# A change to a kernel

A Trainium2 kernel in Tile for eight cores. Each change is traced through the code before it is run; then its result is given, and at the end why.

## The inputs

From the reference program:

~~~python
D_MODEL = 1024
BATCH = 1
SEQ = 4096
DEPTH = 1
CHUNK = 64
N_LEFT_CHUNKS = 8
BAND = (N_LEFT_CHUNKS + 1) * CHUNK
MIX_WIDTH = D_MODEL
ATTN_WIDTH = MIX_WIDTH // 2
HEAD_DIM = 64
N_HEADS = ATTN_WIDTH // HEAD_DIM
REL_CLIP = 256
POOL_WIDTH = MIX_WIDTH - ATTN_WIDTH
POOL_WINDOWS = (2, 4, 8, 16)
N_POOL_GROUPS = len(POOL_WINDOWS)
POOL_GROUP = POOL_WIDTH // N_POOL_GROUPS
IN_WIDTH = 3 * ATTN_WIDTH + POOL_WIDTH + MIX_WIDTH
EPS = 1e-6
NEG_INF = -1e30
kernel_name = "hybrid_chunk_attn_pool_block"
_drawn_inputs = setup_float32
def setup_float32(seed: int = 0) -> dict:
    key = jax.random.key(0)
    ks = jax.random.split(key, 12)
    f32 = jnp.float32
    x = jax.random.normal(ks[0], (BATCH, SEQ, D_MODEL), f32)
    c = jax.random.normal(ks[1], (BATCH, D_MODEL), f32)
    norm_g = 1.0 + 0.02 * jax.random.normal(ks[2], (DEPTH, D_MODEL), f32)
    w_ada = 0.5 * D_MODEL ** -0.5 * jax.random.normal(ks[3], (DEPTH, D_MODEL, 3 * D_MODEL), f32)
    b_ada = 0.02 * jax.random.normal(ks[4], (DEPTH, 3 * D_MODEL), f32)
    w_in = D_MODEL ** -0.5 * jax.random.normal(ks[5], (DEPTH, D_MODEL, IN_WIDTH), f32)
    q_norm_g = 1.0 + 0.02 * jax.random.normal(ks[6], (DEPTH, HEAD_DIM), f32)
    k_norm_g = 1.0 + 0.02 * jax.random.normal(ks[7], (DEPTH, HEAD_DIM), f32)
    rel_bias = 0.5 * jax.random.normal(ks[8], (DEPTH, N_HEADS, 2 * REL_CLIP + 1), f32)
    w_pool = POOL_GROUP ** -0.5 * jax.random.normal(ks[9], (DEPTH, N_POOL_GROUPS, POOL_GROUP, POOL_GROUP), f32)
    pool_scale = 1.0 + 0.02 * jax.random.normal(ks[10], (DEPTH, POOL_WIDTH), f32)
    w_out = MIX_WIDTH ** -0.5 * jax.random.normal(ks[11], (DEPTH, MIX_WIDTH, D_MODEL), f32)
    return {"x": x, "c": c, "norm_g": norm_g, "w_ada": w_ada, "b_ada": b_ada,
            "w_in": w_in, "q_norm_g": q_norm_g, "k_norm_g": k_norm_g,
            "rel_bias": rel_bias, "w_pool": w_pool, "pool_scale": pool_scale,
            "w_out": w_out}
def setup_float32(seed=0):
    import zlib
    import numpy as np
    out = dict(_drawn_inputs(seed))
    spreads = {}
    factors = {'norm_g': 7.117,
     'b_ada': 3.612,
     'q_norm_g': 8.0,
     'k_norm_g': 8.0,
     'rel_bias': 6.399,
     'pool_scale': 8.0}
    for name, (base, spread) in spreads.items():
        noise = np.random.default_rng([zlib.crc32(name.encode()), seed]).standard_normal(out[name].shape)
        drawn = base * np.exp(spread * noise) if base else spread * noise
        out[name] = __import__('jax').numpy.asarray(drawn.astype(out[name].dtype))
    for name, factor in factors.items():
        out[name] = (out[name] * factor).astype(out[name].dtype)
    return out
def setup_inputs():
    return {k: jnp.asarray(v).astype(jnp.bfloat16) for k, v in setup_float32(0).items()}
~~~

## The kernel

This version passes the check below.

~~~python
import ml_dtypes
import numpy as np
import concourse.bass as bass
from concourse import mybir
from concourse.libnrt import (
    PhysicalAddress,
    get_dma_mask_from_physical,
    logical_to_physical_core_id,
)
from concourse.masks import make_identity
BF = mybir.dt.bfloat16
F32 = mybir.dt.float32
ACT = mybir.ActivationFunctionType
ALU = mybir.AluOpType
AX = mybir.AxisListType
POOL = mybir.EngineType.Pool
SP = mybir.EngineType.SP
N_ARMS = 512
WINDOWS = (2, 4, 8, 16)
EPS = 1e-6
MASKED = -1e30
def input_shard_spec():
    every = ("core_a", "core_b", "hbm")
    return {
        "x": (None, every, None),
        "w_ada": (None, None, every),
        "b_ada": (None, every),
    }
def _band_tables():
    s = np.arange(128)[:, None]
    t = np.arange(128)[None, :]
    t16 = np.arange(16)[None, :]
    body = np.zeros((128, 4, 128), np.float32)
    first = np.zeros((128, 4, 128), np.float32)
    prev = np.zeros((128, 4, 16), np.float32)
    for g, w in enumerate(WINDOWS):
        inside = (s <= t) & (s > t - w)
        body[:, g] = inside / w - (s == t)
        first[:, g] = inside / np.minimum(t + 1, w) - (s == t)
        prev[:, g] = ((s - 128) > (t16 - w)) / w
    flat = lambda a: a.reshape(128, -1)
    ordinary = np.concatenate([flat(body), flat(prev), np.zeros((128, 2))], axis=1)
    rank0 = np.concatenate(
        [flat(first), flat(prev) * 0, np.full((128, 2), MASKED)], axis=1
    )
    per_rank = np.stack([rank0] + [ordinary] * 7)
    return per_rank.astype(ml_dtypes.bfloat16), ordinary.astype(ml_dtypes.bfloat16)
def _targets(arm):
    rank = arm.logical % 8
    base = arm.logical - rank
    phys = [
        logical_to_physical_core_id(base + r, arm.node_id_4 & 1, trn_type="TRN2")
        for r in range(8)
    ]
    return rank, phys
def _engines(phys, src, dst):
    return get_dma_mask_from_physical(phys[src], phys[dst])
def kernel(tc, ins, outs):
    nc = tc.nc
    out = outs[0]
    x, w_in, w_out = ins["x"], ins["w_in"], ins["w_out"]
    per_rank_np, ordinary_np = _band_tables()
    per_rank_tab = nc.inline_tensor(per_rank_np, name="band_first")
    ordinary_tab = nc.inline_tensor(ordinary_np, name="band_rest")
    gate_dram = nc.dram_tensor("gate_row", [8, 128], F32)
    ext_dram = nc.dram_tensor("bias_ext", [8, 768], BF)
    arm_phys = [logical_to_physical_core_id(r, 0, trn_type="TRN2") for r in range(8)]
    into0 = sum(bin(_engines(arm_phys, r, 0)).count("1") for r in range(1, 8))
    from contextlib import ExitStack
    with ExitStack() as es:
        cst = es.enter_context(tc.tile_pool(name="cst", bufs=1))
        big = es.enter_context(tc.tile_pool(name="big", bufs=1))
        wk = es.enter_context(tc.tile_pool(name="wk", bufs=2))
        sm = es.enter_context(tc.tile_pool(name="sm", bufs=4))
        att = es.enter_context(tc.tile_pool(name="att", bufs=3))
        ps = es.enter_context(tc.psum_pool(name="ps", bufs=1))
        def bank(b, shape=(128, 512), dt=F32):
            return ps.tile(list(shape), dt, name=f"bank{b}", offset=2048 * b)
        PV, ASIDE = 5, 18
        fil_banks = [4, 6, 7]
        later, pending, holder = [], set(), [0]
        def flush():
            pending.clear()
            while later:
                later.pop(0)()
        def filt(only=(4, 6, 7), keep=False):
            b = next(b for b in fil_banks if b in only)
            fil_banks.remove(b)
            if not keep:
                fil_banks.append(b)
            if b in pending:
                flush()
            holder[0] = b
            return bank(b)
        ident = cst.tile([128, 128], BF, name="ident")
        ident_f = cst.tile([24, 24], F32, name="ident_f")
        flip = cst.tile([128, 128], BF, name="flip")
        warm = cst.tile([128, 512], BF, name="warm")
        c_rows = cst.tile([8, 128], BF, name="c_rows")
        g_rows = cst.tile([8, 128], BF, name="g_rows")
        stage = cst.tile([8, 128], BF, name="stage")
        cz = cst.tile([128, 8, 9], BF, name="cz")
        gcol = cst.tile([128, 8], F32, name="gcol")
        flag = cst.tile([128, 1], F32, name="flag")
        cols = cst.tile([128, 8], F32, name="cols")
        wada = cst.tile([128, 8, 384], BF, name="wada", tag="wg")
        bada = cst.tile([3, 128], BF, name="bada")
        modrow = cst.tile([3, 128], F32, name="modrow")
        every = cst.tile([24, 128], F32, name="every")
        eps_t = cst.tile([128, 1], F32, name="eps_t")
        modc = cst.tile([128, 16], F32, name="modc")
        G = cst.tile([128, 8], F32, name="G")
        qg = cst.tile([128, 1], F32, name="qg")
        bandF = cst.tile([128, 578], BF, name="bandF")
        bandR = cst.tile([128, 578], BF, name="bandR")
        ext = cst.tile([8, 768], BF, name="ext")
        rb = cst.tile([8, 513], BF, name="rb")
        wpool = cst.tile([128, 4, 128], BF, name="wpool")
        xt = big.tile([128, 4, 1024], BF, name="xt")
        hT = big.tile([128, 8, 512], BF, name="hT")
        win = big.tile([128, 8, 3072], BF, name="win", tag="win")
        wout = big.tile([128, 8, 1024], BF, name="wout")
        kvo = big.tile([128, 2, 4, 512], BF, name="kvo")
        kvh = big.tile([128, 2, 4, 512], BF, name="kvh")
        qz = big.tile([128, 4, 2, 512], BF, name="qz")
        szT = big.tile([128, 8, 512], BF, name="szT")
        u = big.tile([128, 4, 512], BF, name="u")
        uh = big.tile([128, 512], BF, name="uh")
        yT = big.tile([128, 8, 512], BF, name="yT")
        bias = big.tile([128, 8, 640], BF, name="bias")
        kTo, vo = kvo[:, 0], kvo[:, 1]
        kTh, vh = kvh[:, 0], kvh[:, 1]
        es.enter_context(tc.manual_schedule())
        nc.scalar.dma_start(out=c_rows[:], in_=ins["c"][0].rearrange("(a p) -> a p", p=128))
        def load_wada(k, n):
            nc.sync.dma_start(out=wada[:, k:k + n, :], in_=ins["w_ada"][0, k * 128:(k + n) * 128].rearrange("(k p) c -> p k c", p=128))
        load_wada(0, 4)
        def load_x(i):
            nc.sync.dma_start(out=xt[:, i, :], in_=x[0, i * 128:(i + 1) * 128, :])
        for i in range(3):
            load_x(i)
        load_wada(4, 2)
        load_wada(6, 2)
        load_x(3)
        def load_win(c0, k, n, w=512):
            nc.sync.dma_start(
                out=win[:, k:k + n, c0:c0 + w],
                in_=w_in[0, k * 128:(k + n) * 128, c0:c0 + w].rearrange("(k p) c -> p k c", p=128),
            )
        load_win(512, 0, 2)
        load_win(512, 2, 2)
        nc.vector.memset(warm[:], 0.0)
        nc.vector.memset(eps_t[:], EPS)
        nc.vector.memset(cz[:], 0.0)
        nc.vector.memset(uh[:], 0.0)
        warm_act = sm.tile([128, 1], F32, name="ss")
        nc.scalar.activation(out=warm_act[:], in_=eps_t[:], func=ACT.Sqrt)
        nc.scalar.dma_start(out=bada[:], in_=ins["b_ada"][0].rearrange("(a p) -> a p", p=128))
        nc.scalar.dma_start(out=g_rows[:], in_=ins["norm_g"][0].rearrange("(a p) -> a p", p=128))
        nc.gpsimd.dma_start(out=rb[:], in_=ins["rel_bias"][0])
        make_identity(nc, ident[:])
        nc.gpsimd.memset(ident_f[:], 0.0)
        make_identity(nc, ident_f[:], nomemset=True)
        first = ExitStack()
        cc = first.enter_context(
            tc.collective(replica_groups=[list(range(8))], shared_outs=[every[:], kvh[:], uh[:]], sems=3)
        )
        s_mod, s_kv, s_u = cc.sems
        nc.gpsimd.memset(flip[:], 0.0)
        nc.gpsimd.affine_select(out=flip[:], in_=flip[:], compare_op=ALU.not_equal, fill=1.0, base=-127, pattern=[[1, 128]], channel_multiplier=1)
        nc.gpsimd.memset(qz[64:128, :, 0, :], 0.0)
        nc.gpsimd.memset(qz[0:64, :, 1, :], 0.0)
        def spin(n):
            w = bank(7)
            for _ in range(n):
                nc.tensor.matmul(w[:], lhsT=warm[:, 0:128], rhs=warm[:], start=True, stop=True)
        spin(6)
        pc = bank(4, (128, 1024), BF)
        nc.tensor.transpose(pc[:, 0:8], c_rows[:], ident[0:8, 0:8])
        for j in range(3):
            nc.vector.tensor_copy(out=cz[:, :, 4 * j], in_=pc[:, 0:8])
        pm = bank(5)
        def mod_mm(ks):
            for k in ks:
                for j in range(3):
                    nc.tensor.matmul(pm[0:3, 0:128], lhsT=cz[:, k, 3 * j:3 * j + 3], rhs=wada[:, k, j * 128:(j + 1) * 128], start=k == 0 and j == 0, stop=k == 7 and j == 2)
        mod_mm(range(4))
        def rms_stats(i, eng):
            ss = sm.tile([128, 1], F32, name="ss2")
            junk = wk.tile([128, 1024], BF, name="junk", tag="jk", bufs=4)
            if eng == "act":
                nc.scalar.activation(out=junk[:], in_=xt[:, i, :], func=ACT.Square, accum_out=ss[:])
            else:
                nc.vector.tensor_tensor_reduce(out=junk[:], in0=xt[:, i, :], in1=xt[:, i, :], scale=1.0, scalar=0.0, op0=ALU.mult, op1=ALU.add, accum_out=ss[:])
            return ss
        def rms_root(ss):
            sd = sm.tile([128, 1], F32, name="sd")
            nc.scalar.activation(out=sd[:], in_=ss, func=ACT.Sqrt, scale=1.0 / 1024, bias=eps_t[:])
            return sd
        def rms_apply(i, sd):
            rs = sm.tile([128, 1], F32, name="rs")
            nc.vector.reciprocal(out=rs[:], in_=sd[:])
            xi = wk.tile([128, 1024], BF, name="xn", tag="xo", bufs=3)
            nc.vector.tensor_scalar(out=xi[:], in0=xt[:, i, :], scalar1=rs[:], scalar2=None, op0=ALU.mult)
            return xi
        xT = [bank(b, (128, 2, 512), BF) for b in range(4)]
        def rms_turn(i, xi):
            for k in range(8):
                nc.tensor.transpose(xT[k // 2][:, k % 2, i * 128:(i + 1) * 128], xi[:, k * 128:(k + 1) * 128], ident[:])
        pg = bank(4, (128, 1024), BF)
        nc.tensor.transpose(pg[:, 0:8], g_rows[:], ident[0:8, 0:8])
        spin(2)
        sd0 = rms_root(rms_stats(0, "act")[:])
        ss1 = rms_stats(1, "dve")
        xi0 = rms_apply(0, sd0)
        ss2 = rms_stats(2, "act")
        sd1 = rms_root(ss1[:])
        sd2 = rms_root(ss2[:])
        sd3 = rms_root(rms_stats(3, "act")[:])
        mod_mm(range(4, 8))
        xi1 = rms_apply(1, sd1)
        rms_turn(0, xi0)
        nc.vector.tensor_tensor(out=modrow[:], in0=pm[0:3, 0:128], in1=bada[:], op=ALU.add)
        nc.vector.memset(win[0:1, 4, 512:513], 0.0)
        inc = cc.remote_dma_broadcast_einops(every[:], modrow[:], remote_sem=s_mod, repeat="R p f -> S (R p) f")
        load_win(512, 4, 2)
        load_win(512, 6, 2)
        rms_turn(1, xi1)
        xi2 = rms_apply(2, sd2)
        nc.vector.tensor_copy(out=gcol[:], in_=pg[:, 0:8])
        rms_turn(2, xi2)
        xi3 = rms_apply(3, sd3)
        cc.wait_inc(s_mod, inc, acquire=[every[:]])
        pmc = bank(5)
        nc.tensor.transpose(pmc[:, 0:24], every[:], ident_f[:])
        nc.vector.scalar_tensor_tensor(out=G[:], in0=pmc[:, 8:16], scalar=1.0, in1=gcol[:], op0=ALU.add, op1=ALU.mult)
        nc.scalar.copy(out=modc[:], in_=pmc[:, 0:16])
        rms_turn(3, xi3)
        for k in range(8):
            src = xT[k // 2][:, k % 2, :]
            if k in (2, 3, 6, 7):
                nc.scalar.activation(out=hT[:, k, :], in_=src, func=ACT.Identity, scale=G[:, k:k + 1], bias=modc[:, k:k + 1])
            else:
                for t in ((slice(0, 256), slice(256, 512)) if k == 0 else (slice(0, 512),)):
                    nc.vector.tensor_scalar(out=hT[:, k, t], in0=src[:, t], scalar1=G[:, k:k + 1], scalar2=modc[:, k:k + 1], op0=ALU.mult, op1=ALU.add)
        nc.sync.dma_start(out=gate_dram[:, :], in_=every[16:24, :])
        for k in range(0, 8, 4):
            load_win(1024, k, 4)
        nc.sync.dma_start(out=stage[0:4, :], in_=ins["pool_scale"][0].rearrange("(a p) -> a p", p=128))
        for row, name in ((4, "q_norm_g"), (5, "k_norm_g")):
            for half in range(2):
                nc.sync.dma_start(out=stage[row:row + 1, half * 64:(half + 1) * 64], in_=ins[name][:, :])
        nc.gpsimd.tensor_copy(out=ext[:, 0:383], in_=rb[:, 0:1].to_broadcast([8, 383]))
        nc.gpsimd.tensor_copy(out=ext[:, 383:767], in_=rb[:, 0:384])
        nc.gpsimd.memset(ext[:, 767:768], 0.0)
        nc.sync.dma_start(out=ext_dram[:, :], in_=ext[:])
        for k in range(0, 8, 4):
            load_win(0, k, 4)
        pid = nc.sync.partition_id()
        nc.sync.dma_start(out=bandF[:], in_=per_rank_tab[bass.ds(pid, 1), :, :].rearrange("a p c -> (a p) c"))
        nc.sync.dma_start(out=bias[:], in_=bass.AP(ext_dram, 0, [[1, 128], [768, 8], [1, 640]]))
        for k in range(0, 8, 4):
            load_win(1536, k, 4)
        gate_b = cst.tile([128, 1536], F32, name="gate_b", tag="wg")[:, 0:1024]
        nc.sync.dma_start(out=gate_b[:], in_=bass.AP(gate_dram, 0, [[0, 128], [1, 1024]]))
        for k in range(0, 8, 4):
            load_win(2560, k, 4)
        nc.sync.dma_start(out=bandR[:], in_=ordinary_tab[:, :])
        nc.sync.dma_start(out=wpool[:], in_=ins["w_pool"][0].rearrange("g i o -> i g o"))
        def rows_to_cols(tp, n, reverse, ms=range(4)):
            if not reverse:
                for m in ms:
                    nc.tensor.transpose(tp[:, m * 128:(m + 1) * 128], n[:, m * 128:(m + 1) * 128], ident[:])
                return tp
            for m in ms:
                nc.tensor.matmul(tp[:, m * 128:(m + 1) * 128], lhsT=n[:, m * 128:(m + 1) * 128], rhs=flip[:], start=True, stop=True)
            return tp
        def proj_rows(ps, i, c0, ks=range(8)):
            for k in ks:
                nc.tensor.matmul(ps, lhsT=hT[:, k, i * 128:(i + 1) * 128], rhs=win[:, k, c0:c0 + 512], start=k == 0, stop=k == 7)
        def norm_square(ps):
            sq = wk.tile([128, 512], F32, name="sq", tag="jk", bufs=4)
            nc.scalar.activation(out=sq[:], in_=ps, func=ACT.Square)
            return sq
        def norm_stats(sq):
            ss = sm.tile([128, 8], F32, name="hss")
            nc.vector.tensor_reduce(out=ss[:], in_=sq[:].rearrange("p (h d) -> p h d", d=64), axis=AX.X, op=ALU.add)
            sd = sm.tile([128, 8], F32, name="hsd")
            nc.scalar.activation(out=sd[:], in_=ss[:], func=ACT.Sqrt, scale=1.0 / 64, bias=eps_t[:])
            return sd
        def norm_apply(ps, sd):
            rs = sm.tile([128, 8], F32, name="hrs")
            nc.vector.reciprocal(out=rs[:], in_=sd[:])
            n = wk.tile([128, 512], BF, name="hn")
            nc.vector.tensor_tensor(
                out=n[:].rearrange("p (h d) -> p h d", d=64),
                in0=ps.rearrange("p (h d) -> p h d", d=64),
                in1=rs[:].unsqueeze(2).to_broadcast([128, 8, 64]),
                op=ALU.mult,
            )
            return n
        kp = [bank(4 + i) for i in range(4)]
        for k in range(8):
            for i in range(4):
                nc.tensor.matmul(kp[i][:], lhsT=hT[:, k, i * 128:(i + 1) * 128], rhs=win[:, k, 512:1024], start=k == 0, stop=k == 7)
        def k_out(i, n):
            tp = rows_to_cols(bank(4 + i, (128, 1024), BF), n, False)
            nc.vector.tensor_copy(out=kTo[:, :, i * 128:(i + 1) * 128], in_=tp[:, 0:512].rearrange("p (m t) -> p m t", m=4))
        def do_v(i):
            vp = bank(i)
            proj_rows(vp[:], i, 1024)
            nc.scalar.copy(out=vo[:, i, :], in_=vp[:])
        sd0 = norm_stats(norm_square(kp[0][:]))
        sq1 = norm_square(kp[1][:])
        do_sq2 = lambda: norm_square(kp[2][:])
        sd1 = norm_stats(sq1)
        n0 = norm_apply(kp[0][:], sd0)
        sd2 = norm_stats(do_sq2())
        n1 = norm_apply(kp[1][:], sd1)
        sd3 = norm_stats(norm_square(kp[3][:]))
        do_v(0)
        do_v(1)
        n2 = norm_apply(kp[2][:], sd2)
        k_out(0, n0)
        n3 = norm_apply(kp[3][:], sd3)
        do_v(2)
        k_out(1, n1)
        do_v(3)
        k_out(2, n2)
        k_out(3, n3)
        nc.vector.memset(win[0:1, 0, 2048:2049], 0.0)
        def send_next(srcs, dst, sem):
            for arm in tc.SwitchCoreId([POOL], n=N_ARMS):
                rank, phys = _targets(arm)
                to, frm = (rank + 1) % 8, (rank - 1) % 8
                pa = PhysicalAddress.from_phys(phys[to])
                cc.remote_dma_fused([bass.RemoteDMATransfer(
                    dma_engine_mask=_engines(phys, rank, to), srcs=[srcs],
                    dsts=[bass.Dst(dst, rid=arm.pa.rid, pnc=pa.pnc, write_sem=sem.sem)])])
                cc.wait_inc(sem, bin(_engines(phys, frm, rank)).count("1"), acquire=[dst])
        nc.gpsimd.tensor_copy(out=flag[:], in_=bandF[:, 576:577])
        nc.gpsimd.memset(bias[64:128, :, 576:640], MASKED)
        nc.gpsimd.memset(bias[0:64, :, 0:64], MASKED)
        nc.gpsimd.tensor_scalar(out=bias[:, :, 0:128], in0=bias[:, :, 0:128], scalar1=flag[:], scalar2=None, op0=ALU.add)
        nc.gpsimd.tensor_scalar(out=gate_b[:], in0=gate_b[:], scalar1=0.5, scalar2=None, op0=ALU.mult)
        send_next(kvo[:], kvh[:], s_kv)
        for k in range(0, 8, 4):
            load_win(2048, k, 4)
        nc.sync.dma_start(out=wout[:], in_=w_out[0].rearrange("(k p) c -> p k c", p=128))
        pcol = bank(3, (128, 1024), BF)
        nc.tensor.transpose(pcol[:, 0:6], stage[0:6, :], ident[0:6, 0:6])
        nc.vector.tensor_copy(out=cols[:, 0:6], in_=pcol[:, 0:6])
        nc.vector.scalar_tensor_tensor(out=qg[:], in0=cols[:, 4:5], scalar=0.125, in1=cols[:, 5:6], op0=ALU.mult, op1=ALU.mult)
        def q_out(i, n):
            tp = rows_to_cols(bank(7 - i), n, True)
            for hh in range(2):
                ps64 = slice(hh * 64, (hh + 1) * 64)
                dst = qz[ps64, :, hh, i * 128:(i + 1) * 128]
                src = tp[ps64, 0:512].rearrange("p (m t) -> p m t", m=4)
                if hh == 0:
                    nc.vector.tensor_scalar(out=dst, in0=src, scalar1=qg[ps64, :], scalar2=None, op0=ALU.mult)
                else:
                    nc.scalar.activation(out=dst, in_=src, func=ACT.Copy, scale=qg[ps64, :])
        qp = {i: bank(7 - i) for i in (3, 2, 1, 0)}
        qs = lambda i: norm_stats(norm_square(qp[i][:]))
        proj_rows(qp[3][:], 3, 0)
        sd3 = qs(3)
        proj_rows(qp[2][:], 2, 0)
        n3 = norm_apply(qp[3][:], sd3)
        sd2 = qs(2)
        proj_rows(qp[1][:], 1, 0, range(4))
        q_out(3, n3)
        proj_rows(qp[1][:], 1, 0, range(4, 8))
        n2 = norm_apply(qp[2][:], sd2)
        sd1 = qs(1)
        proj_rows(qp[0][:], 0, 0, range(4))
        q_out(2, n2)
        proj_rows(qp[0][:], 0, 0, range(4, 8))
        n1 = norm_apply(qp[1][:], sd1)
        sd0 = qs(0)
        order = [(i, h) for i in (3, 2, 1, 0) for h in range(8)]
        negm, rsum, pvs, pts, ps_ = {}, {}, {}, {}, {}
        def scores(n, hold=False):
            i, h = order[n]
            m, hh = divmod(h, 2)
            sps = bank(2 * (n % 2), (128, 1024))
            tok = slice(i * 128, (i + 1) * 128)
            if h == 0:
                negm[i] = sm.tile([128, 8], F32, name="negm")
                rsum[i] = sm.tile([128, 8], F32, name="rsum")
            nh = (4 - i) * 128
            nc.tensor.matmul(sps[:, 512 - nh:512], lhsT=qz[:, m, hh, tok], rhs=kTh[:, m, i * 128:512], start=True, stop=True)
            nc.tensor.matmul(sps[:, 512:512 + (i + 1) * 128], lhsT=qz[:, m, hh, tok], rhs=kTo[:, m, 0:(i + 1) * 128], start=True, stop=True)
            sp = att.tile([128, 640], F32, name="sp", bufs=2)
            nc.vector.tensor_tensor_reduce(
                out=sp[:], in0=sps[:, i * 128:i * 128 + 640], in1=bias[:, h, :], scale=-1.0, scalar=3.0e38,
                op0=ALU.add, op1=ALU.min, accum_out=negm[i][:, h:h + 1])
            if i > 0:
                t = 4 - i
                blk = bias[:, h, t * 128:(t + 1) * 128]
                nc.gpsimd.tensor_scalar(out=blk, in0=blk, scalar1=flag[:], scalar2=None, op0=ALU.add)
            def weights():
                p = att.tile([128, 640], BF, name="p")
                nc.scalar.activation(out=p[:], in_=sp[:], func=ACT.Exp, scale=-1.0, bias=negm[i][:, h:h + 1], accum_out=rsum[i][:, h:h + 1])
                ps_[n] = p
            if hold:
                return weights
            weights()
        def turn(n):
            p = ps_.pop(n)
            tp = bank(2 * (n % 2) if n < ASIDE else 4, (128, 1024), BF)
            for t in range(5):
                nc.tensor.transpose(tp[:, t * 128:(t + 1) * 128], p[:, t * 128:(t + 1) * 128], ident[:])
            pt = att.tile([128, 640], BF, name="pt", bufs=2)
            nc.vector.tensor_copy(out=pt[:], in_=tp[:, 0:640])
            pts[n] = pt
        def values(n):
            i, h = order[n]
            if h == 0:
                pvs[i] = bank(PV)
            pt = pts.pop(n)
            for t in range(5):
                w = i + t
                v = vh[:, w, h * 64:(h + 1) * 64] if w < 4 else vo[:, w - 4, h * 64:(h + 1) * 64]
                nc.tensor.matmul(pvs[i][:, h * 64:(h + 1) * 64], lhsT=pt[:, t * 128:(t + 1) * 128], rhs=v, start=t == 0, stop=t == 4)
        a_tiles = {}
        def normalise(i, h0, h1):
            if h0 == 0:
                a_tiles[i] = wk.tile([128, 512], BF, name="a")
            rinv = sm.tile([128, 8], F32, name="rinv")
            nc.vector.reciprocal(out=rinv[:, h0:h1], in_=rsum[i][:, h0:h1])
            nc.vector.tensor_tensor(
                out=a_tiles[i][:, h0 * 64:h1 * 64].rearrange("p (h d) -> p h d", d=64),
                in0=pvs[i][:, h0 * 64:h1 * 64].rearrange("p (h d) -> p h d", d=64),
                in1=rinv[:, h0:h1].unsqueeze(2).to_broadcast([128, h1 - h0, 64]), op=ALU.mult)
        def gated(i, m0, m1):
            tok = slice(i * 128, (i + 1) * 128)
            tp = rows_to_cols(filt((6, 7)), a_tiles[i], True, range(m0, m1))
            nc.vector.tensor_tensor(
                out=yT[:, m0:m1, tok], in0=tp[:, m0 * 128:m1 * 128].rearrange("p (m t) -> p m t", t=128),
                in1=szT[:, m0:m1, tok], op=ALU.mult)
        def fill_u(i):
            ps_u = filt()
            for k in range(0, 8, 2):
                proj_rows(ps_u[:], i, 1536, range(k, k + 2))
                if k == 6:
                    nc.scalar.copy(out=u[:, i, :], in_=ps_u[:])
                yield 2
        def fill_z(g, only=(4, 6, 7)):
            zp = filt(only)
            mine = holder[0]
            c0 = 2048 + g * 128
            for k in range(8):
                nc.tensor.matmul(zp[:], lhsT=win[:, k, c0:c0 + 128], rhs=hT[:, k, :], start=k == 0, stop=k == 7)
                if k == 7:
                    t = wk.tile([128, 512], F32, name="t", tag="jk", bufs=4)
                    nc.scalar.activation(out=t[:], in_=zp[:], func=ACT.Tanh, scale=0.5)
                    pending.add(mine)
                    later.append(lambda: nc.vector.scalar_tensor_tensor(out=szT[:, g, :], in0=t[:], scalar=1.0, in1=zp[:], op0=ALU.add, op1=ALU.mult))
                if k % 2:
                    yield 2
        mixes = {}
        def fill_mix(g):
            mp = filt((4,))
            ch = slice(g * 128, (g + 1) * 128)
            for i in (3, 2, 1, 0):
                band = bandF if i == 0 else bandR
                before = uh[:, ch] if i == 0 else u[:, i - 1, ch]
                nc.tensor.matmul(mp[:, i * 128:(i + 1) * 128], lhsT=u[:, i, ch], rhs=band[:, g * 128:(g + 1) * 128], start=True, stop=False)
                nc.tensor.matmul(mp[:, i * 128:i * 128 + 16], lhsT=before, rhs=band[:, 512 + g * 16:512 + (g + 1) * 16], start=False, stop=True)
            mixes[g] = wk.tile([128, 512], BF, name="mix")
            nc.scalar.copy(out=mixes[g][:], in_=mp[:])
            yield 1.2
        def fill_pool(g):
            flush()
            yp = filt((4,))
            nc.tensor.matmul(yp[:], lhsT=wpool[:, g, :], rhs=mixes[g][:], start=True, stop=True)
            t = wk.tile([128, 512], F32, name="t", tag="jk", bufs=4)
            nc.scalar.activation(out=t[:], in_=yp[:], func=ACT.Copy, scale=cols[:, g:g + 1])
            nc.gpsimd.tensor_tensor(out=yT[:, 4 + g, :], in0=t[:], in1=szT[:, 4 + g, :], op=ALU.mult)
            yield 1
        gather = {}
        def open_gather():
            first.close()
            land = [big.tile([128, 7, 1024], BF, name="land3")]
            whole = big.tile([128, 24, 1024], BF, name="land", tag="win")
            land = [whole[:, 7 * i:7 * i + 7, :] for i in range(3)] + [land[0][:]]
            gather["land"] = land
            gather["cc"] = es.enter_context(
                tc.collective(replica_groups=[list(range(8))], shared_outs=[whole[:], land[3]], sems=10))
            yield 0
        def deliver(i, o, cs, n):
            tok = slice(i * 128, (i + 1) * 128)
            cc = gather["cc"]
            sem = cc.sems[n]
            land = gather["land"][i]
            for arm in tc.SwitchCoreId([POOL, SP], n=N_ARMS):
                rank, phys = _targets(arm)
                if rank == 0:
                    if n == 0:
                        cc.wait_entry_barrier(synchronizes=[l for l in gather["land"]])
                    nc.sync.dma_start(out=out[0, tok, cs], in_=o[:, cs])
                    cc.wait_inc(sem, into0, acquire=[land[:, :, cs]])
                    nc.sync.dma_start(
                        out=out[0].rearrange("(r j p) d -> j p r d", r=8, j=4)[i, :, 1:8, cs],
                        in_=land[:, :, cs])
                else:
                    pa = PhysicalAddress.from_phys(phys[0])
                    cc.remote_dma(land[:, rank - 1, cs], o[:, cs], remote_sem=sem, pid=pa.pnc, routing_id=arm.pa.rid, dma_engine_mask=_engines(phys, rank, 0))
        def out_mm(po, i, half, ms, first, last):
            tok = slice(i * 128, (i + 1) * 128)
            for m in ms:
                nc.tensor.matmul(po[:], lhsT=yT[:, m, tok], rhs=wout[:, m, half * 512:(half + 1) * 512], start=first and m == ms[0], stop=last and m == ms[-1])
        def fill_out(i):
            o = wk.tile([128, 1024], BF, name="o", tag="xo", bufs=3)
            cols_of = lambda half: slice(half * 512, (half + 1) * 512)
            def finish(half, po):
                cs = cols_of(half)
                if i == 1:
                    nc.scalar.copy(out=o[:, cs], in_=po[:])
                else:
                    t = wk.tile([128, 512], F32, name="t", tag="jk", bufs=4)
                    nc.scalar.copy(out=t[:], in_=po[:])
                    nc.gpsimd.tensor_tensor(out=o[:, cs], in0=t[:], in1=xt[:, i, cs], op=ALU.add)
                deliver(i, o, cs, 2 * (3 - i) + half)
            if i == 3:
                po = [filt((6, 7)), filt((6, 7))]
                for half in range(2):
                    for ms in ((0, 1), (2, 3), (4, 5)):
                        out_mm(po[half], i, half, ms, ms[0] == 0, False)
                        yield 2
                for half in range(2):
                    out_mm(po[half], i, half, (6, 7), False, True)
                    finish(half, po[half])
                    yield 2
                return
            for half in range(2):
                po = filt((6, 7))
                for ms in ((4, 5), (6, 7), (0, 1), (2, 3)):
                    out_mm(po, i, half, ms, ms[0] == 4, ms[0] == 2)
                    if i == 1 and ms[0] == 6:
                        nc.tensor.matmul(po[:], lhsT=ident[:], rhs=xt[:, i, cols_of(half)], start=False, stop=False)
                        yield 1
                    if ms[0] == 2:
                        finish(half, po)
                    yield 2
        def chain(*gens):
            for g in gens:
                yield from g
        def weave(big, *small, late=0):
            for n, cost in enumerate(big):
                yield cost
                if n % 2 == late and n // 2 < len(small):
                    yield from small[n // 2]
        pace = {3: 5.0, 2: 5.0, 1: 5.0, 0: 2.5}
        zb = (6, 7)
        fillers = chain(
            fill_u(1), fill_u(0),
            fill_z(0, zb), fill_z(1, zb), fill_z(2, zb), fill_z(3, zb),
            weave(fill_z(4, zb), fill_mix(0)),
            weave(fill_z(5, zb), fill_pool(0), fill_mix(1)),
            weave(fill_z(6, zb), fill_pool(1), fill_mix(2)),
            weave(fill_z(7, zb), fill_pool(2), fill_mix(3)),
            fill_pool(3), open_gather(), fill_out(3), fill_out(2), fill_out(1))
        scores(0)
        scores(1)
        u3 = bank(4)
        proj_rows(u3[:], 3, 1536)
        nc.vector.tensor_copy(out=u[:, 3, :], in_=u3[:])
        send_next(u[112:128, 3, :], uh[112:128, :], s_u)
        q_out(1, n1)
        n0 = norm_apply(qp[0][:], sd0)
        u2 = bank(5)
        proj_rows(u2[:], 2, 1536)
        nc.scalar.copy(out=u[:, 2, :], in_=u2[:])
        q_out(0, n0)
        wout_jobs = [(m, half) for m in range(8) for half in range(2)]
        spent, budget = 0.0, 0.0
        for n, (i, h) in enumerate(order):
            turn(n)
            placed = n + 2 >= 32
            weights = None
            if n >= ASIDE and not placed:
                weights = scores(n + 2, True)
                placed = True
            if n > 0:
                values(n - 1)
            if n > 0 and h == 0:
                normalise(i + 1, 0, 8)
            flush()
            if (i, h) in ((2, 4), (1, 1), (0, 1)):
                gated(i + 1, 0, 4)
            if n < 16:
                m, half = wout_jobs[n]
                w = wout[:, m, half * 512:(half + 1) * 512]
                nc.gpsimd.tensor_tensor(out=w, in0=w, in1=gate_b[:, half * 512:(half + 1) * 512], op=ALU.mult)
            if i == 0 and h == 5:
                normalise(0, 0, 4)
            if i == 0 and h == 6:
                gated(0, 0, 2)
            step = pace[i]
            budget += step
            while spent < budget:
                if not placed and spent >= budget - step + 3.9:
                    scores(n + 2)
                    placed = True
                spent += next(fillers, 99)
            if not placed:
                scores(n + 2)
            if weights:
                weights()
        for _ in fillers:
            pass
        o = wk.tile([128, 1024], BF, name="o", tag="xo", bufs=3)
        pieces = [(bank(0), 0, 512), (bank(1), 512, 256), (bank(6), 768, 256)]
        def last_mm(p, ms, first=False, last=False):
            po, c0, w = pieces[p]
            for m in ms:
                nc.tensor.matmul(po[:, 0:w], lhsT=yT[:, m, 0:128], rhs=wout[:, m, c0:c0 + w], start=first and m == ms[0], stop=last and m == ms[-1])
        def last_x(p):
            po, c0, w = pieces[p]
            nc.tensor.matmul(po[:, 0:w], lhsT=ident[:], rhs=xt[:, 0, c0:c0 + w], start=False, stop=False)
        last_mm(0, (4, 5), True)
        values(31)
        normalise(0, 4, 8)
        last_mm(0, (6, 7, 0, 1))
        gated(0, 2, 4)
        last_x(0)
        last_mm(1, (4, 5, 6, 7, 0, 1), True)
        last_x(1)
        last_mm(0, (2, 3), last=True)
        nc.vector.tensor_copy(out=o[:, 0:256], in_=pieces[0][0][:, 0:256])
        deliver(0, o, slice(0, 256), 6)
        nc.vector.tensor_copy(out=o[:, 256:512], in_=pieces[0][0][:, 256:512])
        deliver(0, o, slice(256, 512), 7)
        last_mm(1, (2, 3), last=True)
        nc.scalar.copy(out=o[:, 512:768], in_=pieces[1][0][:, 0:256])
        deliver(0, o, slice(512, 768), 8)
        last_mm(2, (4, 5, 6, 7, 0, 1), True)
        last_x(2)
        last_mm(2, (2, 3), last=True)
        nc.vector.tensor_copy(out=o[:, 768:1024], in_=pieces[2][0][:, 0:256])
        deliver(0, o, slice(768, 1024), 9)
~~~

## The check

Each version is built for the chip and then run in the instruction-level simulator with its race detector on. The run must end, and the outputs must be finite and agree with the reference within bounds. A version can fail by a data race, a semaphore race, a deadlock, NaN or inf, wrong values, a read of memory that it has not written, or a refusal by the build. The simulator fills memory that was never written with NaN and refuses most reads of bytes that still belong to an earlier tile. Tile gives a tile its slot at its first write; tiles of one tag take their slots in the order in which the code first writes them, while other ready work may be reordered; a deadlock over slots is found when the kernel is built.

## Change 1, to the kernel above

~~~diff
--- before.py
+++ after.py
@@ -76,7 +76,7 @@
         ps = es.enter_context(tc.psum_pool(name="ps", bufs=1))
         def bank(b, shape=(128, 512), dt=F32):
             return ps.tile(list(shape), dt, name=f"bank{b}", offset=2048 * b)
-        PV, ASIDE = 5, 18
+        PV, ASIDE = 5, 22
         fil_banks = [4, 6, 7]
         later, pending, holder = [], set(), [0]
         def flush():
@@ -140,8 +140,8 @@
         for i in range(3):
             load_x(i)
         load_wada(4, 2)
+        load_x(3)
         load_wada(6, 2)
-        load_x(3)
         def load_win(c0, k, n, w=512):
             nc.sync.dma_start(
                 out=win[:, k:k + n, c0:c0 + w],
@@ -217,19 +217,20 @@
         sd1 = rms_root(ss1[:])
         sd2 = rms_root(ss2[:])
         sd3 = rms_root(rms_stats(3, "act")[:])
-        mod_mm(range(4, 8))
+        mod_mm(range(4, 6))
         xi1 = rms_apply(1, sd1)
+        xi2 = rms_apply(2, sd2)
         rms_turn(0, xi0)
+        mod_mm(range(6, 8))
         nc.vector.tensor_tensor(out=modrow[:], in0=pm[0:3, 0:128], in1=bada[:], op=ALU.add)
         nc.vector.memset(win[0:1, 4, 512:513], 0.0)
         inc = cc.remote_dma_broadcast_einops(every[:], modrow[:], remote_sem=s_mod, repeat="R p f -> S (R p) f")
         load_win(512, 4, 2)
         load_win(512, 6, 2)
         rms_turn(1, xi1)
-        xi2 = rms_apply(2, sd2)
-        nc.vector.tensor_copy(out=gcol[:], in_=pg[:, 0:8])
         rms_turn(2, xi2)
         xi3 = rms_apply(3, sd3)
+        nc.vector.tensor_copy(out=gcol[:], in_=pg[:, 0:8])
         cc.wait_inc(s_mod, inc, acquire=[every[:]])
         pmc = bank(5)
         nc.tensor.transpose(pmc[:, 0:24], every[:], ident_f[:])
@@ -435,7 +436,7 @@
                 in1=rinv[:, h0:h1].unsqueeze(2).to_broadcast([128, h1 - h0, 64]), op=ALU.mult)
         def gated(i, m0, m1):
             tok = slice(i * 128, (i + 1) * 128)
-            tp = rows_to_cols(filt((6, 7)), a_tiles[i], True, range(m0, m1))
+            tp = rows_to_cols(filt((4,) if i > 1 else (6, 7)), a_tiles[i], True, range(m0, m1))
             nc.vector.tensor_tensor(
                 out=yT[:, m0:m1, tok], in0=tp[:, m0 * 128:m1 * 128].rearrange("p (m t) -> p m t", t=128),
                 in1=szT[:, m0:m1, tok], op=ALU.mult)
@@ -544,6 +545,10 @@
                     if ms[0] == 2:
                         finish(half, po)
                     yield 2
+        def fill_gated(i):
+            flush()
+            gated(i, 0, 4)
+            yield 1
         def chain(*gens):
             for g in gens:
                 yield from g
@@ -557,11 +562,11 @@
         fillers = chain(
             fill_u(1), fill_u(0),
             fill_z(0, zb), fill_z(1, zb), fill_z(2, zb), fill_z(3, zb),
-            weave(fill_z(4, zb), fill_mix(0)),
+            weave(fill_z(4, zb), fill_gated(3), fill_mix(0)),
             weave(fill_z(5, zb), fill_pool(0), fill_mix(1)),
             weave(fill_z(6, zb), fill_pool(1), fill_mix(2)),
             weave(fill_z(7, zb), fill_pool(2), fill_mix(3)),
-            fill_pool(3), open_gather(), fill_out(3), fill_out(2), fill_out(1))
+            open_gather(), weave(fill_out(3), fill_pool(3), late=1), fill_gated(2), fill_out(2), fill_out(1))
         scores(0)
         scores(1)
         u3 = bank(4)
@@ -588,8 +593,8 @@
             if n > 0 and h == 0:
                 normalise(i + 1, 0, 8)
             flush()
-            if (i, h) in ((2, 4), (1, 1), (0, 1)):
-                gated(i + 1, 0, 4)
+            if (i, h) == (0, 1):
+                gated(1, 0, 4)
             if n < 16:
                 m, half = wout_jobs[n]
                 w = wout[:, m, half * 512:(half + 1) * 512]
~~~

### Trace

1. The diff, in order.
 - `ASIDE` goes 18 → 22: `turn(18..21)` moves from bank 4 to banks 0/2, and their `scores(n+2)` is no longer held.
 - `load_x(3)` is issued before `load_wada(6, 2)`.
 - `mod_mm(range(4, 8))` is split around `rms_turn(0, xi0)` (bank 5 against banks 0-3). `xi2` moves ahead of `modrow` (tag `xo`, 3 slots). The `gcol` copy (bank 4) moves behind `xi3`.
 - `gated(i)` uses bank 4 for i > 1, else 6/7.
 - `fill_gated` is new: flush, then `gated(i, 0, 4)`.
 - Filler chain: `fill_gated(3)` goes inside `fill_z(4)`, `fill_pool(3)` inside `fill_out(3)` after `open_gather()`, and `fill_gated(2)` before `fill_out(2)`.
 - Of its three `gated(i + 1, 0, 4)` calls the loop keeps only `gated(1, 0, 4)` at (0,1).

2. Load order. Both loads fill whole regions of `xt` and `wada` that no other writer touches before use. `rms_stats(3)` and `mod_mm(range(6, 8))` wait for their own DMA. Only time changes.

3. Does splitting `mod_mm` break the sum in `pm`? The start flag is set at k=0, j=0 alone, and the stop flag at k=7, j=2. Between the parts come transposes into banks 0-3. The Trainium skill's PSUM page says that a first matmul clears written-bits only in the bank it writes, so bank 5 keeps its bits. `modrow` reads `pm` after the k=6..7 part in the text.

4. Can the new order block? VectorE runs stats 1, xi0, xi1, xi2, `modrow`. PE runs k=4..5, turn 0, k=6..7, turn 1. ScalarE runs stats 0, root 0, stats 2, roots 1 and 2, stats 3, root 3. xi2 needs sd2, which needs earlier ScalarE work and, behind root 1, stats 1, which is earlier on VectorE than xi2; turn 0 needs xi0; `modrow` needs k=7. There is no cycle. Tag `xo` has three slots: xi0, xi1 and xi2 fill them, and xi3 takes xi0's after `rms_turn(0)`, which is earlier in the text.

5. Is `pg` overwritten before the late `gcol` copy? The next tile at bank 4 is `kp[0]`, first written after `hT`, which needs `G`, which reads `gcol`. `pmc` uses bank 5. The copy still precedes `G` on VectorE, and Tile tracks that dependency.

6. When does each filler run? Budget after trip n is 5(n+1) up to n=23 (120), then grows by 2.5. `fill_u(1)`, `fill_u(0)` and z0..z3 cost 8 each, so 48. z4's first yield makes 50, reached at n=9, where the budget is 50 and the loop stops. `fill_gated(3)` therefore runs at n=10. `a_tiles[3]` was written by `normalise(3, 0, 8)` at n=8 (i=2, h=0). `szT[0:4]` has its matmuls done, and `fill_gated` calls `flush()` first, so the last pending `szT` write precedes the read. This order is closed by two trips of margin.

7. Remaining spend: z4 with gated and mix ends at 58.2; z5 at 68.4; z6 at 78.6; z7 at 88.8. `fill_out(3)` begins at n=17 (budget 90). The 16 `wout` products were written in n=0..15, so its operand is ready. `weave(..., late=1)` puts `fill_pool(3)` after the second yield, at 92.8. The matmuls issued before it use m=0..3; (4,5) follow, and (6,7) come last for both halves. `yT[:, 7]` is written by `fill_pool(3)` before m=7 is read, and m=0..3 of token block 3 were written at n=10.

8. `fill_out(3)` ends at 105.8, above n=20's budget of 105. `fill_gated(2)` runs at n=21 (110), after `normalise(2, 0, 8)` at n=16 and before `fill_out(2)`. Is the `a` tag (2 slots) safe? `a_tiles[1]` is written at n=24 and needs `a_tiles[3]` read (n=10). `a_tiles[0]` is written at n=29, after `a_tiles[2]` is read (n=21). The count puts that read eight trips earlier.

9. `gated(1)` at n=25 precedes `fill_out(1)`'s m=0..1: that generator starts at 122.8 in n=25, pauses at 125.8, reaches 127.8 in n=26, and issues (0,1) in n=27. `normalise(1)` was n=24. Order holds.

10. Can two live tiles share bank 4? Its users are `fill_u(1)` (first of `[4, 6, 7]`, held across yields in n=0..1), mixes, pools, `fill_gated(3)` and `fill_gated(2)`, and `turn` from n=22. Mix, pool and gated write and read within one step, with no yield between. The last filler on bank 4 is at n=21, before the first `turn` there, so no interleaving.

11. Banks 6/7. The rotation after `fill_u(0)` (bank 6) is z0:7, z1:6, … z7:6; out3: 7 and 6; out2: 7, 6; gated(1): 7; out1: 6, 7; gated(0,0,2): 6; gated(0,2,4): 7. At n=30 `fill_out(1)` holds 7 (half 1 began at 131.8, n=28), and gated takes 6. `fill_pool(3)` during `fill_out(3)`, which holds both 6 and 7, needs only 4. z7's pending read of bank 6 is flushed by `filt` before out3's second tile takes 6. At the end `pieces[2]` on bank 6 is written after gated(0,2,4) on 7.

12. `ASIDE` 22. For n=18..21, `turn(n)` overwrites bank 2*(n%2) after `sp` of scores n was read, copies to `pt`, and `scores(n+2)` follows in the text on that pair. At n=22, `turn` uses bank 4 while scores(24) goes to banks 0/1, whose scores-22 tile was read into `sp`. `sp` has 2 slots: sp(24) replaces sp(22), already consumed by its `weights`. The bias updates keep the order of scores.

13. `open_gather` before `fill_pool(3)`. The `land` tile reuses tag `win`. Are all `win` readers before it? z7 is the last, and pool 3 reads only `wpool`, `mixes[3]`, `cols` and `szT`. `uh`, shared by the closed collective, was last read in mix 3, earlier. The GpSimd product of pool 3 still precedes every `deliver`. Tag `mix` (2 slots) gains no tile after mix 3, so later use cannot lose it.

14. Operands: `gated` on bank 4 gives VectorE one PSUM and one SBUF input, and `rows_to_cols` writes four 128-column slices of one bank, each a closed group. Legal.

15. Weighing: no fault was met. The riskiest new access is `gated(2)`'s read of `a_tiles[2]`, whose slot is wanted at n=29; the filler count placing `fill_gated(2)` at n=21 closes it. The forecast is a pass.

Verdict before the run: it passes the check (chance of passing: 90 in 100).

### Result

The version passed the check.

## Why change 1 passed

A near version deadlocked:

~~~text
concourse.bass_interp.DeadlockException: Deadlock detected!
Tile bank4_5425 (needed by I-5426, InstMatmult from kernel.py::414) is waiting for a slot of tag 'offset=8192 bytes=2048 bufs=1 align_bytes=32' of pool 'ps' (bufs=1); all of that tag's slots are held by bank4_5420.
If the tiles on a line above must be live at the same time, raise bufs= for their tag or give some of them another tag.
If tiles on the same bytes must be live at the same time, give one of them other bytes, for example with offset= or a larger ring window.
Core 0, ins I-5427, InstMatmult from kernel.py::414 deadlocked waiting for instruction I-5426, InstMatmult from kernel.py::414 to start in instruction I-5427
[cut]
~~~

From that version to this one:

~~~diff
--- before.py
+++ after.py
@@ -437,5 +437,5 @@
         def gated(i, m0, m1):
             tok = slice(i * 128, (i + 1) * 128)
-            tp = rows_to_cols(filt((4, 6, 7) if i > 1 else (6, 7)), a_tiles[i], True, range(m0, m1))
+            tp = rows_to_cols(filt((4,) if i > 1 else (6, 7)), a_tiles[i], True, range(m0, m1))
             nc.vector.tensor_tensor(
                 out=yT[:, m0:m1, tok], in0=tp[:, m0 * 128:m1 * 128].rearrange("p (m t) -> p m t", t=128),
@@ -526,5 +526,5 @@
                 deliver(i, o, cs, 2 * (3 - i) + half)
             if i == 3:
-                po = [filt(), filt()]
+                po = [filt((6, 7)), filt((6, 7))]
                 for half in range(2):
                     for ms in ((0, 1), (2, 3), (4, 5)):
@@ -537,5 +537,5 @@
                 return
             for half in range(2):
-                po = filt() if i > 1 else filt((6, 7))
+                po = filt((6, 7))
                 for ms in ((4, 5), (6, 7), (0, 1), (2, 3)):
                     out_mm(po, i, half, ms, ms[0] == 4, ms[0] == 2)
~~~

The easiest place to break is bank 4, shared by fillers and, from n=22 (`ASIDE` = 22), by `turn`. `ps` has one slot per bank, so a filler that keeps bank 4 open across the `yield` that ends a trip blocks the next `turn`, whose transposes stand on TensorE ahead of the matmuls that would finish the tile. That rule comes from the message and the code.

Here `filt((4,) if i > 1 else (6, 7))` writes and reads bank 4 with no yield between, the last time at n=21, and `po = filt((6, 7))` keeps the long-open output tiles off it.

Counting the hunk headers puts the message's matmul on the transpose in `turn`. In the near version, by hand count, `gated(2)` takes bank 7, so `fill_out(2)` takes 6 and then 4. Its second half opens at spend 114.8 in n=22, issues one pair of matmuls and yields at 116.8. `turn(23)` then wants bank 4. The pair is likely this one; the message gives only the tile names.

By the same count either the `gated` line or the `po = filt((6, 7))` line alone would have avoided it (not run); the third changed line, `po = [filt((6, 7)), filt((6, 7))]`, takes banks 7 and 6 in both versions and decides nothing. Both filler reads still have their data: `a_tiles[3]` is written at n=8 and read at n=10, `a_tiles[2]` at n=16 and n=21.

On a chip. No chip run of this version is shown, and a pass in the simulator leaves that open.

The trace in hindsight. The forecast was right. Step 10 decided it: mix, pool and gated finish with bank 4 inside one step, and the last such use, at n=21, precedes the first `turn` there. Step 11, which keeps `fill_out` on banks 6 and 7, completes it; the near version's deadlock shows that these are the deciding points. The recount agrees: 88.8 where `fill_out(3)` begins, 105.8 where it ends, 106.8 after `fill_gated(2)`, 122.8 where `fill_out(1)` starts. Step 15 named the `a` slot as the riskiest access; it is safe by eight trips, but the near run points to bank 4. The pass settles, in the build and the simulator, the doubts about the `xo` slots, the late `gcol` copy and the earlier `open_gather()`.

To carry over. When fillers and a main loop share a one-slot PSUM bank, run the bank rotation by hand and check that no filler tile stays open on that bank across a yield once the main loop begins to use it.
